# A change to a kernel

A Trainium2 kernel in raw Bass. Each change is traced through the code before it is run; then its result is given, and at the end why.

## The inputs

From the reference program:

~~~python
D_MODEL = 1024
BATCH = 1
SEQ = 1024
DEPTH = 1
D_MIX = D_MODEL
ROPE_THETA = 500000.0
Q_BLOCK = 128
NSA_HEADS = 8
NSA_KV_GROUPS = 2
NSA_HPG = NSA_HEADS // NSA_KV_GROUPS
NSA_HEAD_DIM = 64
NSA_ROPE_DIM = NSA_HEAD_DIM // 4
CMP_BLOCK = 32
CMP_STRIDE = 16
CMP_HIDDEN = 4 * NSA_HEAD_DIM
SLC_BLOCK = 64
SLC_TOPK = 16
WINDOW = 512
FORCE_SCORE = 1e9
MLA_HEADS = 8
MLA_NOPE_DIM = 64
MLA_ROPE_DIM = 32
MLA_V_DIM = 64
MLA_Q_RANK = 384
MLA_KV_RANK = 256
D_FF = 2816
ALPHA = (2.0 * DEPTH) ** 0.25
BETA = (8.0 * DEPTH) ** -0.25
N_MOD = 9
EPS = 1e-5
NSA_Q = NSA_HEADS * NSA_HEAD_DIM
NSA_KV = NSA_KV_GROUPS * NSA_HEAD_DIM
NSA_GATE = 3 * NSA_HEADS
IN_SIZES = [NSA_Q] + [NSA_KV] * 6 + [NSA_GATE, MLA_Q_RANK, MLA_KV_RANK, MLA_ROPE_DIM]
D_IN = sum(IN_SIZES)
kernel_name = "hymba_nsa_mla_macaron_deepnorm_adaln"
_drawn_inputs = setup_inputs
def setup_inputs(seed: int = 0) -> dict:
    key = jax.random.key(seed)
    ks = jax.random.split(key, 24)
    n = lambda k, shape, s: jax.random.normal(k, shape, jnp.float32) * s
    L = DEPTH
    return {
        "x": n(ks[0], (BATCH, SEQ, D_MODEL), 1.0),
        "c": n(ks[1], (BATCH, D_MODEL), 1.0),
        "w_ada": n(ks[2], (L, D_MODEL, N_MOD * D_MODEL), 0.25 * D_MODEL ** -0.5),
        "b_ada": n(ks[3], (L, N_MOD * D_MODEL), 0.01),
        "ln_g": 1.0 + n(ks[4], (L, 3, D_MODEL), 0.02),
        "ln_b": n(ks[5], (L, 3, D_MODEL), 0.02),
        "ffn1_wg": n(ks[6], (L, D_MODEL, D_FF), D_MODEL ** -0.5),
        "ffn1_wu": n(ks[7], (L, D_MODEL, D_FF), D_MODEL ** -0.5),
        "ffn1_wd": n(ks[8], (L, D_FF, D_MODEL), BETA * D_FF ** -0.5),
        "w_in": n(ks[9], (L, D_MODEL, D_IN), D_MODEL ** -0.5),
        "cmp_k_pos": n(ks[10], (L, CMP_BLOCK, NSA_HEAD_DIM), 0.02),
        "cmp_k_w1": n(ks[11], (L, CMP_BLOCK * NSA_HEAD_DIM, CMP_HIDDEN), (CMP_BLOCK * NSA_HEAD_DIM) ** -0.5),
        "cmp_k_w2": n(ks[12], (L, CMP_HIDDEN, NSA_HEAD_DIM), CMP_HIDDEN ** -0.5),
        "cmp_v_pos": n(ks[13], (L, CMP_BLOCK, NSA_HEAD_DIM), 0.02),
        "cmp_v_w1": n(ks[14], (L, CMP_BLOCK * NSA_HEAD_DIM, CMP_HIDDEN), (CMP_BLOCK * NSA_HEAD_DIM) ** -0.5),
        "cmp_v_w2": n(ks[15], (L, CMP_HIDDEN, NSA_HEAD_DIM), CMP_HIDDEN ** -0.5),
        "mla_q_norm": 1.0 + n(ks[16], (L, MLA_Q_RANK), 0.02),
        "mla_kv_norm": 1.0 + n(ks[17], (L, MLA_KV_RANK), 0.02),
        "mla_w_uq": n(ks[18], (L, MLA_Q_RANK, MLA_HEADS * (MLA_NOPE_DIM + MLA_ROPE_DIM)), MLA_Q_RANK ** -0.5),
        "mla_w_ukv": n(ks[19], (L, MLA_KV_RANK, MLA_HEADS * (MLA_NOPE_DIM + MLA_V_DIM)), MLA_KV_RANK ** -0.5),
        "w_out": n(ks[20], (L, D_MIX, D_MODEL), BETA * D_MIX ** -0.5),
        "ffn2_wg": n(ks[21], (L, D_MODEL, D_FF), D_MODEL ** -0.5),
        "ffn2_wu": n(ks[22], (L, D_MODEL, D_FF), D_MODEL ** -0.5),
        "ffn2_wd": n(ks[23], (L, D_FF, D_MODEL), BETA * D_FF ** -0.5),
    }
def setup_inputs(seed=0):
    import zlib
    import numpy as np
    out = dict(_drawn_inputs(seed))
    spreads = {}
    factors = {'b_ada': 7.767,
     'cmp_k_pos': 50.813,
     'cmp_k_w1': 3.713,
     'cmp_k_w2': 3.694,
     'cmp_v_pos': 64.0,
     'mla_q_norm': 8.0,
     'mla_kv_norm': 8.0}
    for name, (base, spread) in spreads.items():
        noise = np.random.default_rng([zlib.crc32(name.encode()), seed]).standard_normal(out[name].shape)
        drawn = base * np.exp(spread * noise) if base else spread * noise
        out[name] = __import__('jax').numpy.asarray(drawn.astype(out[name].dtype))
    for name, factor in factors.items():
        out[name] = (out[name] * factor).astype(out[name].dtype)
    return out
~~~

## The kernel

This version passes the check below. Parts that the changes do not touch are left out, as marked.

~~~python
from contextlib import ExitStack
import concourse.bass as bass
from concourse import mybir
F32 = mybir.dt.float32
F32R = mybir.dt.float32r
ALU = mybir.AluOpType
ACT = mybir.ActivationFunctionType
AX = mybir.AxisListType.X
P = 128
HALF = 512
T = 1024
D = 1024
TT = T // P
DC = D // P
D_FF = 2816
FC = D_FF // P
N_MOD = 9
EARLY = 2
LATE = N_MOD - EARLY
ALPHA = 2.0 ** 0.25
EPS = 1e-5
HD = 64
# ... lines 23 to 33 left out
COL_KR = COL_CKV + KV_RANK
ROPE_N = 16
ROPE_M = 32
D_IN = COL_KR + ROPE_M
LATENTS = ((COL_CQ, Q_RANK), (COL_CKV, KV_RANK))
MD = HD + ROPE_M
COL_QM = HEADS * HD
# ... lines 41 to 52 left out
class Scope:
    finished = []
    def __init__(self, nc, stage, side="left"):
        self.nc, self.stage, self.side, self.stack, self.sems = nc, stage, side, ExitStack(), []
# ... lines 57 to 59 left out
    def __exit__(self, *a):
        Scope.finished += self.sems
        return self.stack.__exit__(*a)
    def sb(self, name, shape, dt=F32):
        return self.stack.enter_context(self.nc.sbuf_tensor(f"{self.stage}_{name}", shape, dt, side=self.side))
    def ps(self, name, shape):
        return self.stack.enter_context(self.nc.psum_tensor(f"{self.stage}_{name}", shape, F32))
    def sem(self, name):
        self.sems.append(self.nc.alloc_semaphore(f"{self.stage}_{name}"))
        return self.sems[-1]
    def block(self):
        return self.stack.enter_context(self.nc.Block())
def constants(nc, ident, ones):
    with Scope(nc, "const") as s:
        filled = s.sem("filled")
        block = s.block()
        @block.gpsimd
        def _(pool):
            pool.memset(ones[:, :], 1.0)
            pool.memset(ident[:, :], 0.0).then_inc(filled, 1)
            pool.wait_ge(filled, 1)
            pool.affine_select(out=ident[:, :], in_=ident[:, :], compare_op=ALU.not_equal, fill=1.0,
                               base=0, pattern=[[-1, P]], channel_multiplier=1)
def column_sums(pe, ones, part, vectors, cols, done):
    for at, n in enumerate(vectors):
        for cc in range(DC):
            last = pe.matmul(cols[:, at, cc:cc + 1], part[:, n, cc * P:(cc + 1) * P], ones[:, 0:1], start=True, stop=True)
    last.then_inc(done, 1)
def row_sums(pe, ones, part, vectors, rows, done):
    for at, n in enumerate(vectors):
        for h in range(2):
# ... lines 91 to 105 stand in the diff
        block = s.block()
        w_src = w_ada[0].rearrange("(p k) n -> p k n", k=DC)
        b_src = b_ada.rearrange("l (v n) -> l v n", n=D)
        @block.sync
        def _(sp):
# ... lines 111 to 129 stand in the diff
            pool.memset(part_late[:, :, :], 0.0).then_inc(zeroed, 1)
        @block.scalar
        def _(act):
            act.wait_ge(c_in, 16)
            act.activation(silu_c[:, :], c_col[:, :], ACT.Silu).then_inc(silu_done, 1)
            act.wait_ge(norm_turned, 1)
            act.activation(norm_cols[:, :, :, :].rearrange("p a n c -> p (a n c)"), norm_ps[:, :], ACT.Copy)
            act.wait_ge(summed, 1)
            act.activation(shift[:, 0, :], cols[:, 0, :], ACT.Identity)
            act.activation(scale[:, 0, :], cols[:, 1, :], ACT.Identity, bias=ones[:, 0:1])
        @block.vector
        def _(dve):
            dve.wait_ge(silu_done, 1)
            dve.wait_ge(b_in, 32)
            def weigh(v):
                for k in range(DC):
                    dve.wait_ge(w_in[k], v * 16 + 16)
# ... lines 147 to 153 stand in the diff
        @block.tensor
        def _(pe):
            pe.wait_ge(norm_in, 32)
            pe.transpose(norm_ps[:, :], norm_rows[:, :], ident[0:2 * 3 * DC, 0:2 * 3 * DC]).then_inc(norm_turned, 1)
            pe.wait_ge(w_used, EARLY * DC)
            column_sums(pe, ones, part, (0, 1), cols, summed)
class Turn:
    SLOTS = 4
    def __init__(self, s, banks, units, ident):
        self.banks, self.units, self.ident = banks, units, ident
        self.u = s.sb("u", [P, self.SLOTS, HALF])
        self.tp = s.ps("tp", [P, banks, HALF])
        self.turned, self.placed, self.lo_done = s.sem("turned"), s.sem("placed"), s.sem("lo_done")
        self.hi_act, self.hi_dve = s.sem("hi_act"), s.sem("hi_dve")
        plain = units[0][3] is None
# ... lines 169 to 173 left out
    def pe(self, pe, m):
        if m >= self.banks:
            pe.wait_ge(self.bank_read, m - self.banks + 1)
        for i, tile in enumerate(self.units[m][0]):
            t = pe.transpose(self.bank(m)[:, i * P:(i + 1) * P], tile, self.ident[:, :])
        t.then_inc(self.turned, 1)
    def act(self, act, m):
        tiles, hi, lo, scale, shift = self.units[m]
        u = self.u[:, m % self.SLOTS, :]
        act.wait_ge(self.turned, m + 1)
        if scale is None:
# ... lines 185 to 188 left out
        if shift is None:
            act.activation(u, self.bank(m), ACT.Copy, scale=scale).then_inc(self.placed, 1)
        else:
            act.activation(u, self.bank(m), ACT.Identity, scale=scale, bias=shift).then_inc(self.placed, 1)
# ... lines 193 to 195 left out
    def dve(self, dve, m):
        tiles, hi, lo, scale, shift = self.units[m]
        u = self.bank(m) if scale is None else self.u[:, m % self.SLOTS, :]
        if self.by_act[m]:
            dve.wait_ge(self.hi_act, self.made[m])
        else:
            dve.wait_ge(self.placed, m + 1)
            dve.tensor_copy(hi, u).then_inc(self.hi_dve, 1)
            dve.wait_ge(self.hi_dve, self.made[m])
        dve.tensor_tensor(lo, u, hi.bitcast(F32), ALU.subtract).then_inc(self.lo_done, 1)
def row_units(x, scale, shift, u_hi, u_lo):
    units = []
    for h in range(2):
        for c in range(DC):
            cols = slice(h * HALF, (h + 1) * HALF)
# ... lines 211 to 217 stand in the diff
        @block.sync
        def _(sp):
            ahead(sp)
            if reload is not None:
                for i in range(TT):
                    sp.dma_start(reload[0][:, i, :], reload[1][i * P:(i + 1) * P, :]).then_inc(reload[2], 16)
# ... lines 224 to 229 stand in the diff
            for m in range(len(turn.units)):
                turn.act(act, m)
        @block.vector
        def _(dve):
            for m in range(len(turn.units)):
                turn.dve(dve, m)
class Residual:
    def __init__(self, s, norm_rows):
        self.norm_rows = norm_rows
        self.ticks = s.sem("ticks")
        if norm_rows is not None:
            self.gain, self.offset = s.sb("gain", [P, D]), s.sb("offset", [P, D])
            self.rows_in = s.sem("rows_in")
    def load(self, sp):
        if self.norm_rows is not None:
            for place, rows in zip((self.gain, self.offset), self.norm_rows):
                sp.dma_start(place[:, :], rows.to_broadcast([P, D])).then_inc(self.rows_in, 16)
    def grow(self, dve, x_sb, i):
        x = x_sb[:, i, :]
        if self.norm_rows is None:
# ... lines 250 to 256 left out
    def ends(self, i):
        return i + 1 if self.norm_rows is None else 2 * i + 2
LATE_TILES = DC // 2
class HiddenWeights:
    def __init__(self, s, wg, wu, wd):
        self.raw = {k: s.sb(f"w{k}_raw", [P, DC, P]) for k in "gud"}
        self.landed = {k: s.sem(f"w{k}_landed") for k in "gud"}
        self.src = {k: a[0].rearrange("(c p) n -> p c n", p=P) for k, a in (("g", wg), ("u", wu))}
        self.src["d"] = wd[0].rearrange("(f p) n -> f p n", p=P)
    def load(self, sp, k, f):
        if k == "d":
            at = self.src["d"][bass.ts(f, 1)].rearrange("a p n -> p (a n)")
            sp.dma_start(self.raw["d"][:, :, :].rearrange("p c n -> p (c n)"), at).then_inc(self.landed["d"], 16)
        else:
            sp.dma_start(self.raw[k][:, :, :], self.src[k][:, :, bass.ts(f, P)]).then_inc(self.landed[k], 16)
    def ahead(self, sp):
        for k in "gud":
            self.load(sp, k, 0)
def swiglu(nc, stage, weights, gate_dram, x_sb, u_hi, u_lo, norm_rows=None, late=None):
    with Scope(nc, stage) as s:
        raw, landed = weights.raw, weights.landed
        hi = {k: s.sb(f"w{k}_hi", [P, DC, P], F32R) for k in "gud"}
        lo = {k: s.sb(f"w{k}_lo", [P, DC, P], F32R) for k in "gud"}
        wd_gated = s.sb("wd_gated", [P, D])
        gate = s.sb("gate", [P, D])
# ... lines 282 to 295 left out
        if late is not None:
            w_ada, silu_c, ones, part_late = late
            gate_summed = s.sem("gate_summed")
            ada = s.sb("ada", [P, 2, D])
            ada_in, weighed = [s.sem(f"ada_in{n}") for n in range(2)], s.sem("weighed")
            ada_src = w_ada[0].rearrange("(p k) n -> p k n", k=DC)
            parts = part_late[:, :, :].rearrange("p v n -> p (v n)")
        block = s.block()
# ... lines 304 to 312 left out
        def late_steps(eng, one, rest):
            if late is None:
# ... lines 315 to 320 left out
            if rest is not None:
# ... lines 322 to 331 left out
        def _(sp):
            def load(f):
                for k in "gud":
                    sp.wait_ge(gated if k == "d" else split[k], f)
                    weights.load(sp, k, f)
            if gate_dram is not None:
                sp.dma_start(gate[:, :], gate_dram.to_broadcast([P, D])).then_inc(gate_in, 16)
            residual.load(sp)
            load(1)
            with sp.Fori(2, FC) as f:
                load(f)
        @block.gpsimd
        def _(pool):
            def bring(f, parity):
                if isinstance(f, int):
                    for k in range(DC if f == 0 else 0):
                        if k >= 2:
                            pool.wait_ge(weighed, k - 1)
                        pool.dma_start(ada[:, k % 2, :], ada_src[:, k, EARLY * D:(EARLY + 1) * D]).then_inc(ada_in[k % 2], 16)
                    return
                for j in range(LATE_TILES):
                    pool.wait_ge(weighed, f * LATE_TILES + (j - 1))
                    at = ada_src[:, parity * LATE_TILES + j, bass.ds(EARLY * D + (f - parity) * (D // 2), D)]
                    pool.dma_start(ada[:, j % 2, :], at).then_inc(ada_in[j % 2], 16)
            if late is not None:
                late_steps(pool, bring, None)
        @block.scalar
        def _(act):
# ... lines 360 to 368 left out
            def step(f, parity):
                act.wait_ge(landed["u"], f * 16 + 16)
# ... lines 371 to 377 left out
                if not_last(f):
                    act.wait_ge(landed["g"], f * 16 + 32)
# ... lines 380 to 384 left out
            act.wait_ge(landed["g"], 16)
# ... lines 386 to 393 left out
        def _(dve):
# ... lines 395 to 397 left out
            def gate_down(f):
                dve.wait_ge(landed["d"], f * 16 + 16)
# ... lines 400 to 423 left out
            def weigh_gate():
                for k in range(DC):
# ... lines 426 to 428 left out
                    dve.scalar_tensor_tensor(out=part_late[:, 0, :], in0=ada[:, k % 2, :], scalar=silu_c[:, k:k + 1],
                                             in1=part_late[:, 0, :], op0=ALU.mult, op1=ALU.add).then_inc(weighed, 1)
            def weigh(f, parity, tiles):
                acc = parts[:, bass.ds((f - parity) * (D // 2), D)]
# ... lines 433 to 516 left out
class Normalise:
    def __init__(self, s, x_sb):
        self.x_sb = x_sb
# ... lines 520 to 531 left out
    def statistics(self, dve, i):
        for h in range(2):
            dve.bn_stats(self.stats[:, i, h, :], self.x_sb[:, i, h * HALF:(h + 1) * HALF]).then_inc(self.halved, 1)
# ... lines 535 to 549 left out
    def apply(self, act, i):
# ... lines 551 to 554 left out
        act.activation(x, x, ACT.Identity, scale=self.rstd[:, i:i + 1], bias=self.minus_mean[:, i:i + 1]).then_inc(self.normed, 1)
def norm_turn(nc, stage, x_sb, n, norm_cols, shift, scale, ident, u_hi, u_lo, ahead, late=None):
    with Scope(nc, stage) as s:
# ... lines 558 to 561 left out
        if late is not None:
            ones, part_late, gate_dram, shifts, scales = late
            gate = s.sb("gate", [P, 2, D])
            cols = s.ps("cols", [P, 4, DC])
            rows = s.ps("rows", [P, 2, D])
# ... lines 567 to 569 left out
        block = s.block()
        @block.sync
        def _(sp):
            ahead(sp)
            if late is not None:
                sp.wait_ge(gate_made, 2)
                sp.dma_start(gate_dram.unsqueeze(0), gate[0:1, :, :]).then_inc(gate_out, 16)
                sp.wait_ge(gate_out, 16)
        @block.tensor
        def _(pe):
            if late is not None:
                column_sums(pe, ones, part_late, (1, 2, 4, 5), cols, cols_summed)
            for half in range(2):
                pe.wait_ge(norm.normed, (half + 1) * TT // 2)
                for m in range(half * DC, (half + 1) * DC):
                    turn.pe(pe, m)
                if half == 0 and late is not None:
                    row_sums(pe, ones, part_late, (3, 6), rows, rows_summed)
        @block.scalar
        def _(act):
            norm.root(act, 0)
            for i in range(TT):
                norm.apply(act, i)
                if i == 2 and late is not None:
                    act.wait_ge(cols_summed, 1)
                    for m in range(2):
                        act.activation(shifts[:, m + 1, :], cols[:, 2 * m, :], ACT.Identity).then_inc(cols_out, 1)
                        act.activation(scales[:, m + 1, :], cols[:, 2 * m + 1, :], ACT.Identity, bias=ones[:, 0:1]).then_inc(cols_out, 1)
# ... lines 598 to 601 left out
            for m in range(TT // 2, len(turn.units)):
                turn.act(act, m)
                if m == TT and late is not None:
                    act.wait_ge(rows_summed, 1)
                    for n, part in enumerate((1.0, 0.5)):
                        act.activation(gate[0:1, n, :], rows[0:1, n, :], ACT.Copy, scale=part, bias=part).then_inc(gate_made, 1)
        @block.vector
        def _(dve):
            norm.begin(dve)
            for i in range(TT):
                norm.factor(dve, i)
                if i == 3:
                    if late is not None:
                        dve.wait_ge(cols_out, 4)
                    dve.tensor_tensor(gain[:, :], norm_cols[:, 0, n, :], scale, ALU.mult).then_inc(folded, 1)
                    dve.tensor_tensor(offset[:, :], norm_cols[:, 1, n, :], scale, ALU.mult).then_inc(offset_scaled, 1)
                    dve.wait_ge(offset_scaled, 1)
                    dve.tensor_tensor(offset[:, :], offset[:, :], shift, ALU.add).then_inc(folded, 1)
                if i >= TT // 2 + 1:
                    turn.dve(dve, i - TT // 2 - 1)
            for m in range(TT // 2 - 1, len(turn.units)):
                turn.dve(dve, m)
def norm_out(nc, stage, x_sb, g_dram, b_dram, out_dram):
    with Scope(nc, stage) as s:
# ... lines 626 to 629 left out
        block = s.block()
        @block.sync
        def _(sp):
            sp.dma_start(g_row[:, :], g_dram.to_broadcast([P, D])).then_inc(rows_in, 16)
            sp.dma_start(b_row[:, :], b_dram.to_broadcast([P, D])).then_inc(rows_in, 16)
            for i in range(TT):
                sp.wait_ge(shifted, i + 1)
                sp.dma_start(out_dram[0, i * P:(i + 1) * P, :], x_sb[:, i, :]).then_inc(stored, 16)
            sp.wait_ge(stored, 16 * TT)
        @block.scalar
        def _(act):
            norm.root(act, 0)
            for i in range(TT):
                norm.apply(act, i)
        @block.vector
        def _(dve):
            def scale_tile(i):
                if i == 0:
                    dve.wait_ge(rows_in, 32)
                dve.wait_ge(norm.normed, i + 1)
                dve.tensor_tensor(x_sb[:, i, :], x_sb[:, i, :], g_row[:, :], ALU.mult).then_inc(scaled, 1)
            norm.begin(dve)
            for i in range(TT):
                norm.factor(dve, i)
                if i:
                    scale_tile(i - 1)
            scale_tile(TT - 1)
        @block.gpsimd
        def _(pool):
            pool.wait_ge(rows_in, 32)
            for i in range(TT):
                pool.wait_ge(scaled, i + 1)
                pool.tensor_tensor(x_sb[:, i, :], x_sb[:, i, :], b_row[:, :], ALU.add).then_inc(shifted, 1)
class Chunks:
    SLOTS = 4
    def __init__(self, s, w_dram, width, gate_dram=None):
        self.width, self.gate_dram = width, gate_dram
        self.raw = s.sb("w_raw", [P, self.SLOTS, width])
        self.landed = [s.sem(f"w_landed{k}") for k in range(self.SLOTS)]
# ... lines 669 to 672 left out
    def load(self, sp, n, c):
        k = c % self.SLOTS
        sp.dma_start(self.raw[:, k, :], self.src[:, c, bass.ds(n * self.width, self.width)]).then_inc(self.landed[k], 16)
    def ahead(self, sp):
# ... lines 677 to 680 left out
def project(nc, stage, chunks, blocks, u_hi, u_lo, out, out_in=None, beside=None):
    slots, width, gated_too = chunks.SLOTS, chunks.width, chunks.gate_dram is not None
    raw, landed = chunks.raw, chunks.landed
    with Scope(nc, stage) as s:
        hi = s.sb("w_hi", [P, slots, width], F32R)
        lo = s.sb("w_lo", [P, slots, width], F32R)
        if beside is not None:
            x_sb, norm_rows, x_dram, x_out, table = beside
            residual = Residual(s, norm_rows)
            rope = RopeSparse(s)
        acc = s.ps("acc", [P, TT, HALF])
        gated, hi_ready, split = s.sem("gated"), s.sem("hi_ready"), s.sem("split")
        used, row_done, taken = s.sem("used"), s.sem("row_done"), s.sem("taken")
        block = s.block()
# ... lines 695 to 722 left out
        def _(sp):
            def load(n, first=0):
                for c in range(first, DC):
                    sp.wait_ge(split, n * DC + c - slots + 1)
                    chunks.load(sp, n, c)
            load(0, slots)
            if beside is not None:
                residual.load(sp)
                for i in range(TT):
                    sp.wait_ge(residual.ticks, residual.ends(i))
                    sp.dma_start(x_dram[i * P:(i + 1) * P, :], x_sb[:, i, :]).then_inc(x_out, 16)
            steps(sp, load, True)
            if beside is not None:
                sp.wait_ge(x_out, 16 * TT)
        @block.scalar
        def _(act):
            def make_hi(n, c):
                k = c % slots
                if not gated_too:
                    act.wait_ge(landed[k], (n * 2 + c // slots) * 16 + 16)
# ... lines 743 to 757 left out
        def _(dve):
            def make_lo(n, c):
                k = c % slots
                if gated_too:
                    dve.wait_ge(landed[k], (n * 2 + c // slots) * 16 + 16)
# ... lines 763 to 774 left out
            def take(n):
                if gated_too:
                    if n == 0:
                        dve.wait_ge(*out_in)
                    for i in range(TT):
                        dve.wait_ge(row_done, n * TT + i + 1)
                        at = out[:, i, bass.ds(n * width, width)]
                        dve.tensor_tensor(at, at, acc[:, i, 0:width], ALU.add).then_inc(taken, 1)
# ... lines 783 to 788 left out
        def _(pe):
            def one(n):
                for c in range(DC):
                    pe.wait_ge(split, n * DC + c + 1)
                    for i in range(TT):
                        if c == 0 and later(n, 0):
                            pe.wait_ge(taken, (n - 1) * TT + i + 1)
                        for m, (u, w) in enumerate(((u_hi, hi), (u_hi, lo), (u_lo, hi))):
                            last = pe.matmul(acc[:, i, 0:width], u[:, c, i * P:(i + 1) * P], w[:, c % slots, :],
                                             start=(c == 0 and m == 0), stop=(c == DC - 1 and m == 2))
                        if c == DC - 1:
                            last.then_inc(row_done, 1)
                    if c < DC - 1:
                        last.then_inc(used, 1)
            steps(pe, one)
def rope_rows(eng, at, heads, half, cos, sin, tmp, ticks):
    sem, n = ticks
# ... lines 806 to 823 left out
        half = ROPE_N // 2
# ... lines 825 to 834 left out
        half = ROPE_M // 2
# ... lines 836 to 839 left out
def sparse_inputs(nc, stage, h, table, gates, ident, pos, w1, w2, k_hi, k_lo, v, kc_hi, kc_lo, vc, rstd):
    with Scope(nc, stage) as s:
# ... lines 842 to 859 left out
        w_in, w2_in, pos_in, padded = [s.sem(f"w_in{n}") for n in range(2)], s.sem("w2_in"), s.sem("pos_in"), s.sem("padded")
# ... lines 861 to 864 left out
        block = s.block()
# ... lines 866 to 869 left out
        def _(sp):
            for kv in range(2):
                sp.dma_start(w1_sb[:, kv, :, :], w1[kv][0].rearrange("(a p) n -> p a n", p=P)).then_inc(w_in[kv], 16)
                if kv == 0:
                    with nc.allow_non_contiguous_dma(reason="two small tables of positions, their dimension on partitions"):
                        for n in range(2):
                            sp.dma_start(pos_sb[:, n, :], pos[n][0].rearrange("(a j) d -> (j d) a", j=2)).then_inc(pos_in, 16)
                for twice in range(2):
                    sp.dma_start(w2_sb[:, kv, :, twice * HD:(twice + 1) * HD],
                                 w2[kv][0].rearrange("(m p) d -> p m d", p=P)).then_inc(w2_in, 16)
        @block.tensor
        def _(pe):
# ... lines 882 to 889 left out
            for kv in range(2):
                pe.wait_ge(w_in[kv], 16)
# ... lines 892 to 912 left out
        def _(pool):
            pool.memset(blocks[:, :, :, :, N_CMP:CMP_PAD], 0.0).then_inc(padded, 1)
            for i in range(TT):
                rope.tile(pool, h, table, i)
        @block.scalar
        def _(act):
# ... lines 919 to 930 left out
            for br in range(2):
                for g in range(GROUPS):
                    rows = h[:, :, col_v[br] + g * HD:col_v[br] + (g + 1) * HD]
                    act.activation(v[:, br, g, :, 0:HD], rows, ACT.Copy).then_inc(v_hi_done, 1)
# ... lines 935 to 944 left out
            for n, (col, rank) in enumerate(LATENTS):
                act.activation(root[:, n, :], sums[:, n, :], ACT.Sqrt, scale=1.0 / rank, bias=eps[:, 0:1]).then_inc(rooted, 1)
# ... lines 947 to 955 left out
        def _(dve):
# ... lines 957 to 972 left out
            for n, (br, g) in enumerate((br, g) for br in range(2) for g in range(GROUPS)):
                dve.wait_ge(v_hi_done, n + 1)
                rows = h[:, :, col_v[br] + g * HD:col_v[br] + (g + 1) * HD]
# ... lines 976 to 983 left out
def masks(nc, stage, ident, ident_r, causal, window, compressed):
    with Scope(nc, stage) as s:
        width = 2 * P + TT * CMP_PAD
        m = s.sb("m", [P, width])
        zeroed, cut, copied = s.sem("zeroed"), s.sem("cut"), s.sem("copied")
        block = s.block()
        @block.gpsimd
        def _(pool):
            pool.memset(m[:, :], 0.0).then_inc(zeroed, 1)
            pool.wait_ge(zeroed, 1)
            pool.affine_select(out=m[:, 0:P], in_=m[:, 0:P], compare_op=ALU.is_ge, fill=MASKED, base=0,
                               pattern=[[-1, P]], channel_multiplier=1).then_inc(cut, 1)
            pool.affine_select(out=m[:, P:2 * P], in_=m[:, P:2 * P], compare_op=ALU.is_gt, fill=MASKED, base=0,
                               pattern=[[1, P]], channel_multiplier=-1).then_inc(cut, 1)
            last = m[:, 2 * P:width].rearrange("p (i n) -> p i n", n=CMP_PAD)
            pool.affine_select(out=last, in_=last, compare_op=ALU.is_ge, fill=MASKED, base=1 - CMP_BLOCK,
                               pattern=[[P, TT], [-CMP_STRIDE, CMP_PAD]], channel_multiplier=1).then_inc(cut, 1)
        @block.vector
        def _(dve):
            dve.tensor_copy(ident_r[:, :], ident[:, :])
            dve.wait_ge(cut, 3)
            dve.tensor_copy(causal[:, :], m[:, 0:P])
            dve.tensor_copy(window[:, :], m[:, P:2 * P])
            dve.tensor_copy(compressed[:, :, :], m[:, 2 * P:width].rearrange("p (i n) -> p i n", n=CMP_PAD))
class LatentWeights:
# ... lines 1009 to 1015 left out
    def ahead(self, sp):
# ... lines 1017 to 1019 left out
        with self.nc.allow_non_contiguous_dma(reason="two norms' gains, one column each chunk"):
            for place, row in ((self.gain[:, 0:q_chunks], self.q_norm), (self.gain[:, q_chunks:], self.kv_norm)):
                sp.dma_start(place, row[0].rearrange("(c p) -> p c", p=P)).then_inc(self.gain_in, 16)
def latent_inputs(nc, stage, h, table, ident, weights, q_hi, q_lo, kv_hi, kv_lo, ukv_hi, ukv_lo, v):
    with Scope(nc, stage) as s:
# ... lines 1025 to 1044 left out
        block = s.block()
# ... lines 1046 to 1051 left out
        def _(act):
            for kind, n in order:
                if kind == "w":
                    raw, hi, lo, c, landed = chunks[n]
                    act.wait_ge(landed, 16)
                    act.activation(hi[:, c, :], raw[:, c, :], ACT.Copy).then_inc(hi_ready, 1)
                elif kind == "u":
                    if n == 0:
                        act.wait_ge(weights.gain_in, 32)
                    turn.act(act, n)
                else:
                    act.wait_ge(v_done, n + 1)
                    act.activation(v[:, :, n, 0:HD], v_ps[:, n % 3, :].rearrange("p (h d) -> p h d", d=HD), ACT.Copy).then_inc(v_hi_done, 1)
            for n in range(2 * TT):
                i, e = divmod(n, 2)
                act.wait_ge(q_done, n + 1)
                at = h[:, i, COL_QM + e * half_q:COL_QM + (e + 1) * half_q]
                act.activation(at, q_ps[:, n % 3, 0:half_q], ACT.Copy, scale=MLA_SCALE).then_inc(q_taken, 1)
        @block.vector
        def _(dve):
            for kind, n in order:
                if kind == "w":
                    raw, hi, lo, c, landed = chunks[n]
                    dve.wait_ge(hi_ready, n + 1)
                    dve.tensor_tensor(lo[:, c, :], raw[:, c, :], hi[:, c, :].bitcast(F32), ALU.subtract).then_inc(split, 1)
                elif kind == "u":
                    turn.dve(dve, n)
                else:
                    dve.wait_ge(v_hi_done, n + 1)
                    dve.tensor_tensor(v[:, :, n, HD:2 * HD], v_ps[:, n % 3, :].rearrange("p (h d) -> p h d", d=HD),
                                      v[:, :, n, 0:HD].bitcast(F32), ALU.subtract).then_inc(v_lo_done, 1)
            for i in range(TT):
                dve.wait_ge(q_taken, 2 * (i + 1))
                rope.tile(dve, h, table, i)
        @block.tensor
        def _(pe):
# ... lines 1088 to 1090 left out
            for i in range(TT):
# ... lines 1092 to 1097 left out
                rows = slice(i * P, (i + 1) * P)
# ... lines 1099 to 1131 left out
        self.before = before
# ... lines 1133 to 1137 left out
def attend(nc, stage, units, staging, ident, ident_r, slots, lead, burst, early, ahead=None, beside=None):
# ... lines 1139 to 1161 left out
        for k, block in enumerate(u.blocks):
# ... lines 1163 to 1195 left out
    with Scope(nc, stage) as s:
# ... lines 1197 to 1213 left out
        block = s.block()
        bank_of = lambda step: ring[:, ring_no[step] % RING, :] if step in ring_no else None
        @block.sync
        def _(sp):
            if ahead is not None:
                ahead(sp)
        @block.tensor
        def _(pe):
            for step in steps:
# ... lines 1223 to 1229 left out
                elif kind == "score":
                    m = score_no[step]
                    pe.wait_ge(ring_free, ring_no[[x for x in steps if x[0] == "stage" and x[1] <= n][-1]] + 1)
# ... lines 1233 to 1302 left out
        def _(dve):
            guards = 0
            for step in steps:
# ... lines 1306 to 1311 left out
                elif kind == "score":
# ... lines 1313 to 1315 left out
                    if min(u.widths) == max(u.widths):
                        rows = scores[:, m % 2, 0:u.together * (u.columns(1).start or T)]
                        rows = rows.rearrange("p (r c) -> p r c", r=u.together)[:, :, 0:u.widths[0]]
# ... lines 1319 to 1371 left out
def sparse_attention(nc, stage, h, k_hi, k_lo, v, kc_hi, kc_lo, vc, gates, ident, ident_r, causal, window, compressed,
                     rstd, ahead):
    with Scope(nc, stage) as s:
        q = s.sb("q", [P, 2, HPG, P], F32R)
        class Staging:
            def places(self, t, side):
                for odd in range(2):
                    own, other = slice(odd * HD, (odd + 1) * HD), slice((1 - odd) * HD, (2 - odd) * HD)
                    rows = side[own, 0:2 * P].rearrange("p (a n) -> p a n", a=2)
                    yield rows, q[own, t % 2, odd::2, :], q[other, t % 2, odd::2, :]
            def pe(self, pe, t, side):
                g, i = divmod(t, TT)
                for pair in range(2):
                    col = COL_Q + (g * HPG + 2 * pair) * HD
                    last = pe.transpose(side[:, pair * P:(pair + 1) * P], h[:, i, col:col + P], ident[:, :])
                return last
            def act(self, act, t, side):
                for rows, hi, lo in self.places(t, side):
                    last = act.activation(hi, rows, ACT.Copy, scale=NSA_SCALE)
                return last
            def dve(self, dve, t, side):
                for rows, hi, lo in self.places(t, side):
                    last = dve.scalar_tensor_tensor(out=lo, in0=rows, scalar=NSA_SCALE, in1=hi.bitcast(F32),
# ... lines 1395 to 1425 left out
        attend(nc, stage + "a", units, Staging(), ident, ident_r, 3, lead=4 * T, burst=1, early=1, ahead=ahead,
               beside=scale_latents)
def latent_attention(nc, stage, h, kv_hi, kv_lo, ukv_hi, ukv_lo, v, ident, ident_r, causal):
    with Scope(nc, stage) as s:
# ... lines 1430 to 1433 left out
        class Staging:
            def pe(self, pe, what, side):
# ... lines 1436 to 1442 left out
                for r in range(4):
                    if what[0] == "q":
                        _, head, half = what
                        rows = h[:, 4 * half + r, COL_QM + head * MD:COL_QM + (head + 1) * MD]
                    else:
                        rows = h[:, 4 * what[1] + r, COL_KR - HD:COL_KR + ROPE_M]
                    last = pe.transpose(side[0:MD, r * P:(r + 1) * P], rows, ident[:, :])
                return last
            def places(self, what, side):
# ... lines 1452 to 1454 left out
                cols = slice(what[-1] * HALF, (what[-1] + 1) * HALF)
# ... lines 1456 to 1459 left out
            def act(self, act, what, side):
                for rows, hi, lo in self.places(what, side):
                    last = act.activation(hi, rows, ACT.Copy)
                return last
            def dve(self, dve, what, side):
                for rows, hi, lo in self.places(what, side):
                    last = dve.tensor_tensor(lo, rows, hi.bitcast(F32), ALU.subtract)
                return last
        def unit(head, half):
            blocks = list(range(4 * half + 4))
            b = head % 2
            col = COL_QM + head * HD
            out = h[:, 4 * half:4 * half + 4, col:col + HD]
            def key_of(r, c0, w):
                rows = slice(r * P, (r + 1) * P)
                hi, lo = q_hi[0:MD, half, rows], q_lo[0:MD, half, rows]
                return [(hi, k_hi[0:MD, b, c0:c0 + w]), (hi, k_lo[0:MD, b, c0:c0 + w]), (lo, k_hi[0:MD, b, c0:c0 + w])]
            before = [("k", head, half), ("q", head, half)]
            if head == 0:
                before = [("r", half)] + before
            widths = [(4 * half + r + 1) * P for r in range(4)]
            return Unit(blocks, P, lambda j: max(0, j - 4 * half), key_of, widths,
# ... lines 1482 to 1496 stand in the diff
    Scope.finished = []
def layer(nc, x, c, w_ada, b_ada, ln_g, ln_b, ffn1_wg, ffn1_wu, ffn1_wd, w_in, cmp_k_pos, cmp_k_w1, cmp_k_w2,
          cmp_v_pos, cmp_v_w1, cmp_v_w2, mla_q_norm, mla_kv_norm, mla_w_uq, mla_w_ukv, w_out, ffn2_wg, ffn2_wu,
          ffn2_wd, rope_table, out):
    Scope.finished = []
    gate_dram = nc.dram_tensor("gate_rows", [2, D], F32, kind="Internal").ap()
    x_dram = nc.dram_tensor("x_rows", [T, D], F32, kind="Internal").ap()
    norm_rows = lambda n: (ln_g[0, n:n + 1, :], ln_b[0, n:n + 1, :])
    with Scope(nc, "all") as a:
        ident = a.sb("ident", [P, P])
        ones = a.sb("ones", [P, P])
        ident_r = a.sb("ident_r", [P, P], F32R)
        causal = a.sb("causal", [P, P], F32R)
        window = a.sb("window", [P, P], F32R)
        compressed = a.sb("compressed", [P, TT, CMP_PAD], F32R)
        table = a.sb("table", [P, TT, ROPE_N + ROPE_M])
        gates = a.sb("gates", [P, TT, N_GATE])
        shift = a.sb("shift", [P, 3, DC])
# ... lines 1515 to 1537 stand in the diff
                              chunks.ahead, late=(ones, part_late, gate_dram, shift, scale))
                h = h_alive.enter_context(Scope(nc, "h")).sb("h", [P, TT, D_IN])
                project(nc, "in", chunks, 4, u_hi, u_lo, h, beside=(x_sb, norm_rows(0), x_dram, x_out, table))
            clear_semaphores(nc)
            latent_in = Scope(nc, "latent_w", side="right")
            latent_in.__enter__()
            latent_weights = LatentWeights(nc, latent_in, mla_w_uq, mla_w_ukv, mla_q_norm, mla_kv_norm)
            with Scope(nc, "sparse") as b:
                k_hi = b.sb("k_hi", [P, 2, GROUPS, T], F32R)
                k_lo = b.sb("k_lo", [P, 2, GROUPS, T], F32R)
                v = b.sb("v", [P, 2, GROUPS, TT, P], F32R)
                kc_hi = b.sb("kc_hi", [P, GROUPS, CMP_PAD], F32R)
                kc_lo = b.sb("kc_lo", [P, GROUPS, CMP_PAD], F32R)
                vc = b.sb("vc", [P, GROUPS, P], F32R)
                rstd = b.sb("rstd", [P, 2, TT])
                sparse_inputs(nc, "sparse_in", h, table, gates, ident, (cmp_k_pos, cmp_v_pos), (cmp_k_w1, cmp_v_w1),
                              (cmp_k_w2, cmp_v_w2), k_hi, k_lo, v, kc_hi, kc_lo, vc, rstd)
                sparse_attention(nc, "nsa", h, k_hi, k_lo, v, kc_hi, kc_lo, vc, gates, ident, ident_r, causal, window,
                                 compressed, rstd, latent_weights.ahead)
            with Scope(nc, "latent") as b:
# ... lines 1558 to 1562 left out
                with Scope(nc, "queries") as t:
                    q_hi = t.sb("q_hi", [P, 3, T], F32R)
                    q_lo = t.sb("q_lo", [P, 3, T], F32R)
                    latent_inputs(nc, "latent_in", h, table, ident, latent_weights, q_hi, q_lo, kv_hi, kv_lo, ukv_hi,
                                  ukv_lo, v)
                latent_in.__exit__(None, None, None)
                latent_attention(nc, "mla", h, kv_hi, kv_lo, ukv_hi, ukv_lo, v, ident, ident_r, causal)
            clear_semaphores(nc)
            r = Scope(nc, "mix_out", side="right")
            r.__enter__()
            x_sb = r.sb("x", [P, TT, D])
            u_hi = r.sb("u_hi", [P, DC, T], F32R)
            u_lo = r.sb("u_lo", [P, DC, T], F32R)
            x_back = r.sem("x_back")
            chunks_in = Scope(nc, "w_out", side="right")
            chunks_in.__enter__()
            chunks = Chunks(chunks_in, w_out[0], HALF, gate_dram[0:1, :])
            modulated_transpose(nc, "turn3", h, None, None, ident, u_hi, u_lo, chunks.ahead, (x_sb, x_dram, x_back))
        project(nc, "out", chunks, 2, u_hi, u_lo, x_sb, (x_back, 16 * TT))
        chunks_in.__exit__(None, None, None)
        with Scope(nc, "ffn2") as w:
            weights = HiddenWeights(w, ffn2_wg, ffn2_wu, ffn2_wd)
            norm_turn(nc, "norm2", x_sb, 1, norm_cols, shift[:, 2, :], scale[:, 2, :], ident, u_hi, u_lo, weights.ahead)
            swiglu(nc, "glu2", weights, gate_dram[1:2, :], x_sb, u_hi, u_lo, norm_rows(1))
        norm_out(nc, "norm3", x_sb, *norm_rows(2), out)
        r.__exit__(None, None, None)
INPUTS = ("x", "c", "w_ada", "b_ada", "ln_g", "ln_b", "ffn1_wg", "ffn1_wu", "ffn1_wd", "w_in", "cmp_k_pos", "cmp_k_w1",
# ... lines 1590 to 1595 left out
        half = width // 2
# ... lines 1597 to 1600 left out
def kernel(**inputs):
# ... lines 1602 to 1608 left out
    out = nc.dram_tensor("out_x", (1, T, D), F32, kind="ExternalOutput").ap()
# ... lines 1610 to 1612 left out
~~~

## The check

Each version is built for the chip and then run in the instruction-level simulator with its race detector on. The run must end, and the outputs must be finite and agree with the reference within bounds. A version can fail by a data race, a semaphore race, a deadlock, NaN or inf, wrong values, a read of memory that it has not written, or a refusal by the build. The simulator fills memory that was never written with NaN and refuses most reads of bytes that still belong to an earlier tile.

## Change 1, to the kernel above

~~~diff
--- before.py
+++ after.py
@@ -91,15 +91,16 @@
             last = pe.matmul(rows[0:1, at, h * HALF:(h + 1) * HALF], ones[:, 0:1],
                              part[:, n, h * HALF:(h + 1) * HALF], start=True, stop=True)
     last.then_inc(done, 1)
-def modulation(nc, c, w_ada, b_ada, ln_g, ln_b, x, ident, ones, x_sb, silu_c, part_late, norm_cols, shift, scale):
+def modulation(nc, c, w_ada, b_ada, ln_g, ln_b, x, ident, ones, x_sb, silu_c, part_late, norm_cols, shift, scale,
+               rope_table, table, x_in):
     with Scope(nc, "mod") as s:
         c_col = s.sb("c_col", [P, DC])
-        w = s.sb("w", [P, DC, D])
+        w = s.sb("w", [P, EARLY, DC, D])
         part = s.sb("part", [P, EARLY, D])
         norm_rows = s.sb("norm_rows", [2 * 3 * DC, P])
         cols = s.ps("cols", [P, 2, DC])
         norm_ps = s.ps("norm_ps", [P, 2 * 3 * DC])
-        x_in, c_in, b_in, w_in = s.sem("x_in"), s.sem("c_in"), s.sem("b_in"), [s.sem(f"w_in{k}") for k in range(DC)]
+        c_in, b_in, table_in, w_in = s.sem("c_in"), s.sem("b_in"), s.sem("table_in"), [s.sem(f"w_in{k}") for k in range(DC)]
         zeroed, silu_done, w_used = s.sem("zeroed"), s.sem("silu_done"), s.sem("w_used")
         summed = s.sem("summed")
         norm_in, norm_turned = s.sem("norm_in"), s.sem("norm_turned")
@@ -111,19 +112,18 @@
             sp.dma_start(c_col[:, :], c.rearrange("b (p k) -> (b p) k", k=DC)).then_inc(c_in, 16)
             for n, rows_dram in enumerate((ln_g, ln_b)):
                 sp.dma_start(norm_rows[n * 3 * DC:(n + 1) * 3 * DC, :], rows_dram[0].rearrange("n (c p) -> (n c) p", p=P)).then_inc(norm_in, 16)
-            def load(v):
+            for v in range(EARLY):
                 for k in range(DC):
-                    if v:
-                        sp.wait_ge(w_used, (v - 1) * DC + k + 1)
-                    sp.dma_start(w[:, k, :], w_src[:, k, v * D:(v + 1) * D]).then_inc(w_in[k], 16)
-            load(0)
-            sp.wait_ge(zeroed, 1)
-            sp.dma_start(part[0:1, :, :], b_src[:, 0:EARLY, :]).then_inc(b_in, 16)
-            sp.dma_start(part_late[0:1, :, :], b_src[:, EARLY:N_MOD, :]).then_inc(b_in, 16)
-            for v in range(1, EARLY):
-                load(v)
-            sp.dma_start(x_sb[:, :, :], x[0].rearrange("(i p) d -> p i d", p=P)).then_inc(x_in, 16)
-            sp.wait_ge(x_in, 16)
+                    sp.dma_start(w[:, v, k, :], w_src[:, k, v * D:(v + 1) * D]).then_inc(w_in[k], 16)
+                    if v == 0 and k == 2:
+                        sp.wait_ge(zeroed, 1)
+                        sp.dma_start(part[0:1, :, :], b_src[:, 0:EARLY, :]).then_inc(b_in, 16)
+                        sp.dma_start(part_late[0:1, :, :], b_src[:, EARLY:N_MOD, :]).then_inc(b_in, 16)
+            sp.dma_start(table[:, :, :], rope_table.rearrange("(i p) d -> p i d", p=P)).then_inc(table_in, 16)
+            for half in range(2):
+                tiles = slice(half * TT // 2, (half + 1) * TT // 2)
+                sp.dma_start(x_sb[:, tiles, :], x[0].rearrange("(i p) d -> p i d", p=P)[:, tiles, :]).then_inc(x_in, 16)
+            sp.wait_ge(table_in, 16)
         @block.gpsimd
         def _(pool):
             pool.memset(part[:, :, :], 0.0)
@@ -147,7 +147,7 @@
                     if v or k:
                         dve.wait_ge(w_used, v * DC + k)
                     acc = part[:, v, :]
-                    dve.scalar_tensor_tensor(out=acc, in0=w[:, k, :], scalar=silu_c[:, k:k + 1], in1=acc,
+                    dve.scalar_tensor_tensor(out=acc, in0=w[:, v, k, :], scalar=silu_c[:, k:k + 1], in1=acc,
                                              op0=ALU.mult, op1=ALU.add).then_inc(w_used, 1)
             for v in range(EARLY):
                 weigh(v)
@@ -211,7 +211,7 @@
             units.append(([x[:, 4 * h + i, c * P:(c + 1) * P] for i in range(4)], u_hi[:, c, cols], u_lo[:, c, cols],
                           None if scale is None else scale[:, c:c + 1], None if scale is None else shift[:, c:c + 1]))
     return units
-def modulated_transpose(nc, stage, x_sb, shift, scale, ident, u_hi, u_lo, ahead, reload=None):
+def modulated_transpose(nc, stage, x_sb, shift, scale, ident, u_hi, u_lo, ahead, reload=None, arrives=None):
     with Scope(nc, stage) as s:
         turn = Turn(s, 6, row_units(x_sb, scale, shift, u_hi, u_lo), ident)
         block = s.block()
@@ -224,6 +224,8 @@
         @block.tensor
         def _(pe):
             for m in range(len(turn.units)):
+                if arrives is not None and m % DC == 0:
+                    pe.wait_ge(arrives, 16 * (m // DC + 1))
                 turn.pe(pe, m)
         @block.scalar
         def _(act):
@@ -1482,15 +1484,6 @@
                         lambda r: [((4 * half + r) * P, causal[:, :])], lambda j: v[:, head, j, :], out, False, None, before)
         units = [unit(head, half) for head in range(HEADS) for half in range(2)]
         attend(nc, stage + "a", units, Staging(), ident, ident_r, 2, lead=4 * T, burst=9, early=1)
-def load_rows(nc, stage, pairs):
-    with Scope(nc, stage) as s:
-        landed = s.sem("landed")
-        block = s.block()
-        @block.sync
-        def _(sp):
-            for place, rows in pairs:
-                sp.dma_start(place, rows.rearrange("(i p) d -> p i d", p=P)).then_inc(landed, 16)
-            sp.wait_ge(landed, 16 * len(pairs))
 def clear_semaphores(nc):
     nc.clear_and_free_semaphores(Scope.finished)
     nc.all_engine_barrier()
@@ -1515,23 +1508,22 @@
         scale = a.sb("scale", [P, 3, DC])
         silu_c = a.sb("silu_c", [P, DC])
         norm_cols = a.sb("norm_cols", [P, 2, 3, DC])
-        x_out = a.sem("x_out")
+        x_in, x_out = a.sem("x_in"), a.sem("x_out")
         constants(nc, ident, ones)
         masks(nc, "masks", ident, ident_r, causal, window, compressed)
-        load_rows(nc, "tables", [(table[:, :, :], rope_table)])
         with ExitStack() as h_alive:
             with Scope(nc, "mix_in", side="right") as r:
                 x_sb = r.sb("x", [P, TT, D])
                 with Scope(nc, "late") as t:
                     part_late = t.sb("part_late", [P, LATE, D])
                     modulation(nc, c, w_ada, b_ada, ln_g, ln_b, x, ident, ones, x_sb, silu_c, part_late, norm_cols, shift,
-                               scale)
+                               scale, rope_table, table, x_in)
                     u_hi = r.sb("u_hi", [P, DC, T], F32R)
                     u_lo = r.sb("u_lo", [P, DC, T], F32R)
                     with Scope(nc, "ffn1") as w:
                         weights = HiddenWeights(w, ffn1_wg, ffn1_wu, ffn1_wd)
                         modulated_transpose(nc, "turn1", x_sb, shift[:, 0, :], scale[:, 0, :], ident, u_hi, u_lo,
-                                            weights.ahead)
+                                            weights.ahead, arrives=x_in)
                         swiglu(nc, "glu1", weights, None, x_sb, u_hi, u_lo, late=(w_ada, silu_c, ones, part_late))
                     chunks = Chunks(r, w_in[0], D_IN // 4)
                     norm_turn(nc, "norm1", x_sb, 0, norm_cols, shift[:, 1, :], scale[:, 1, :], ident, u_hi, u_lo,
~~~

### Trace

1. The hunks, in order.
 - `modulation` signature and allocations: `w` becomes `[P, EARLY, DC, D]`, `x_in` becomes a parameter, and `table_in` is new.
 - SP queue of `modulation`: 16 weight loads with no `w_used` wait, bias loads moved inside after k = 2, a table load, and `x_sb` in two halves on `x_in`. The final wait is on `table_in` only.
 - `weigh`: reads `w[:, v, k, :]`.
 - `modulated_transpose`: new argument `arrives`, with a PE wait at m = 0 and m = 8.
 - `load_rows` is removed.
 - `layer`: `x_in` is allocated in scope "all", the "tables" stage is dropped, and new arguments are passed.

2. Space. `w` is 2·8·1024·4 = 65536 bytes per partition, 32768 more than before. Beside it stand `x_sb` 32768, `part_late` 28672 and `part` 8192, which makes 135168 bytes. The visible constants add well under 10 KiB. `u_hi` and `u_lo` are allocated only after `mod` closes. The total stays far from the roughly 208 KiB limit, so space closes.

3. Weight destinations. The loads write `w[:, v, k, :]`, shape [128, 1024], from `w_src[:, k, v*D:(v+1)*D]`, also [128, 1024]. (v, k) runs (0,0)…(0,7), (1,0)…(1,7), giving 16 distinct regions of 4 KiB per partition. No buffer is reused, so the removed `sp.wait_ge(w_used, ...)` no longer protects any bytes. The write-after-read question closes by the added dimension.

4. The removed wait had a second effect. In the old code, for v = 1 and k = 0, SP waited `w_used >= 1`. That increment comes from the first `scalar_tensor_tensor`, which follows `dve.wait_ge(w_in[0], 16)`. The second load on `w_in[0]` was therefore issued only after the first load's 16 increments had been seen. The same holds at k = 7: the wait was `w_used >= 8`. What orders the two loads on each `w_in[k]` now?

5. By hand for k = 0: SP issues load (0,0) with `.then_inc(w_in[0], 16)`, then (0,1) and (0,2), waits `zeroed >= 1`, issues two bias loads, then (0,3)…(0,7), then load (1,0) on `w_in[0]` again. The only wait between them is on `zeroed`, a Pool memset count. It says nothing about a DMA. For k = 3 and k = 7 not even that wait lies between (0,k) and (1,k).

6. The consumer: `dve.wait_ge(w_in[k], v * 16 + 16)` gives 16 for v = 0. The Trainium skill's page "DMA: Bandwidth & Descriptors" says that up to 16 engines post their increments independently, and that two DMAs in flight on one semaphore can satisfy a wait before the earlier one has fully landed. It also says completion is not FIFO per issuing engine. For example, 15 increments of load (0,0) and 1 of load (1,0) reach 16 with one engine's share of `w[:, 0, 0, :]` missing. Does issue spacing close this? Seven other loads stand between the pair, but spacing is only timing. Does `dve.wait_ge(b_in, 32)` close it? That covers the two bias loads only. Does `silu_done` close it? It follows `c_in`, a different load. Nothing orders load (1,k) after the wait at 16. The v = 0 wait can be met by different increments, for all eight k. The v = 1 wait at 32 needs both loads and is sound.

7. Bias loads. `pool` clears `part` and then `part_late` before `zeroed` rises, as the printed last memset shows. SP waits for `zeroed` before both bias writes, and each has its own region. `dve.wait_ge(b_in, 32)` is the complete total. Pool does not depend on SP in the printed lines, so no cycle appears.

8. Table. The load has the same rearranged source and [128, 8, 48] shape as the removed stage. `sp.wait_ge(table_in, 16)` is the sole increment's full count, before the block ends. Readers of `table` come in `project` and later, so the removed `load_rows` leaves no uncovered reader.

9. `x_sb` halves. `half = 0` gives tiles 0:4 and `half = 1` gives 4:8, so the destinations are disjoint. `row_units` has h outer and c inner: m = 0..7 read tiles 0..3 and m = 8..15 read tiles 4..7. PE waits `arrives >= 16` at m = 0 and 32 at m = 8. The indices match, but both DMAs are issued back to back on the one semaphore `x_in`. The wait at 16 can be made up of both halves' increments, with tiles 0..3 incomplete. The wait at 32 is complete. If the `mod` block ended only after all DMAs had landed, this would be harmless; its final wait is on `table_in`, and that page gives no order between DMAs. This is a second instance of the same fault.

10. Later readers of `x_sb`. ACT and DVE in turn1 read PSUM produced by PE. `swiglu` updates `x_sb` in a following block, after PE has passed 32. The lifetime of `x_in` is that of scope "all", so it is not in `Scope.finished` when `clear_semaphores` runs, and it starts at zero. `turn3` passes no `arrives`, so its PE path is unchanged and relies on `h` alone.

11. DVE operands. `w[:, v, k, :]` is an SBUF fp32 row with partition dimension 0, step 1 and 1024 elements, like `acc`. The accumulation is still ordered by `dve.wait_ge(w_used, v * DC + k)`: 1 at (0,1), 8 at (1,0) and 15 at (1,7). Sixteen increments in total reach `w_used = EARLY * DC`, which PE expects. This closes.

12. Weighing. Space, shapes, indices and deadlock all close. The earliest fault is `dve.wait_ge(w_in[0], 16)`, which increments from loads (0,0) and (1,0) can jointly meet. `x_in` at 16 repeats it in the next stage. The same gap could also appear as a data race on `w` or as stale weights, but its direct form is two unordered increments of one semaphore with a partial wait. A semaphore race is the forecast. The remaining doubt is whether the detector treats DMAs of one queue as ordered.

Verdict before the run: it fails with a semaphore race (chance of passing: 14 in 100).

### Result

The version failed with a semaphore race.

~~~text
SemaphoreRace: SP (I-121) increments semaphore 109:mod_w_in0 from 16 to 32 and is not ordered after DVE (I-151)'s wait for it >= 16, which can be met by SP (I-110) (incremented it to 16) and also by this update: on hardware the wait may pass after either.
~~~

## Trying a fix

Steps 4 to 6 found it: SP's load (1,0), I-121, takes `mod_w_in0` from 16 to 32, unordered after DVE I-151's wait for 16, meant for load (0,0), I-110. Each load needs its own count. Step 9's `x_in` needs the same cure.

~~~diff
--- before.py
+++ after.py
@@ -101,5 +101,6 @@
         cols = s.ps("cols", [P, 2, DC])
         norm_ps = s.ps("norm_ps", [P, 2 * 3 * DC])
-        c_in, b_in, table_in, w_in = s.sem("c_in"), s.sem("b_in"), s.sem("table_in"), [s.sem(f"w_in{k}") for k in range(DC)]
+        c_in, b_in, table_in = s.sem("c_in"), s.sem("b_in"), s.sem("table_in")
+        w_in = [s.sem(f"w_in{k}") for k in range(EARLY * DC)]
         zeroed, silu_done, w_used = s.sem("zeroed"), s.sem("silu_done"), s.sem("w_used")
         summed = s.sem("summed")
@@ -115,5 +116,5 @@
             for v in range(EARLY):
                 for k in range(DC):
-                    sp.dma_start(w[:, v, k, :], w_src[:, k, v * D:(v + 1) * D]).then_inc(w_in[k], 16)
+                    sp.dma_start(w[:, v, k, :], w_src[:, k, v * D:(v + 1) * D]).then_inc(w_in[v * DC + k], 16)
                     if v == 0 and k == 2:
                         sp.wait_ge(zeroed, 1)
@@ -123,5 +124,5 @@
             for half in range(2):
                 tiles = slice(half * TT // 2, (half + 1) * TT // 2)
-                sp.dma_start(x_sb[:, tiles, :], x[0].rearrange("(i p) d -> p i d", p=P)[:, tiles, :]).then_inc(x_in, 16)
+                sp.dma_start(x_sb[:, tiles, :], x[0].rearrange("(i p) d -> p i d", p=P)[:, tiles, :]).then_inc(x_in[half], 16)
             sp.wait_ge(table_in, 16)
         @block.gpsimd
@@ -144,5 +145,5 @@
             def weigh(v):
                 for k in range(DC):
-                    dve.wait_ge(w_in[k], v * 16 + 16)
+                    dve.wait_ge(w_in[v * DC + k], 16)
                     if v or k:
                         dve.wait_ge(w_used, v * DC + k)
@@ -226,5 +227,5 @@
             for m in range(len(turn.units)):
                 if arrives is not None and m % DC == 0:
-                    pe.wait_ge(arrives, 16 * (m // DC + 1))
+                    pe.wait_ge(arrives[m // DC], 16)
                 turn.pe(pe, m)
         @block.scalar
@@ -1509,5 +1510,5 @@
         silu_c = a.sb("silu_c", [P, DC])
         norm_cols = a.sb("norm_cols", [P, 2, 3, DC])
-        x_in, x_out = a.sem("x_in"), a.sem("x_out")
+        x_in, x_out = [a.sem(f"x_in{n}") for n in range(2)], a.sem("x_out")
         constants(nc, ident, ones)
         masks(nc, "masks", ident, ident_r, causal, window, compressed)
~~~

Each of the 16 weight loads and both halves of `x_sb` now has its own semaphore, and every wait for 16 needs one load's full count. No wait is added to SP, so no cycle arises. Nine more semaphores stay allocated until the first clear; `mod_w_in0` stands at 109 of 256, so they likely fit. What remains is a later fault hidden by the first, perhaps around `x_sb` still landing across the block's end. Chance of passing: 88 in 100.

The patched version passed the check.

The pass bears out separate semaphores for the 16 weight loads and the two `x_sb` halves. No run tested the `x_in` hunk alone, and no version was run on a chip. The patch cures the fault and gives up nine semaphores, but no overlap.

"Each load needs its own count" is too strong: an SP wait for the first load's full count would also do. "Nine more semaphores stay allocated until the first clear" holds for eight; the extra `x_in` belongs to scope "all".

## Why change 1 failed

An increment that can meet a wait races when it is ordered neither after the wait nor after the increments counted. The message names the wait, and between I-110 and I-121 SP waits only on `zeroed`, which orders neither. `sp.wait_ge(w_used, ...)` gave that order before. The Trainium skill's page "DMA: Bandwidth & Descriptors" supports the rule: two in-flight DMAs on one semaphore were observed on trn2 to leave stale partitions. A chip can therefore read an incomplete `w[:, 0, 0, :]`; this kernel was not run there.

The trace in hindsight. The forecast was right. Steps 4 to 6 decided it: the lost `w_used` wait, then the wait at 16. The result settles step 12's doubt for this case: the queue alone does not order the increments of its two DMAs on `mod_w_in0`.

Step 6, false: "Seven other loads stand between the pair". For its k = 0 example, seven weight loads and two bias loads do, nine in all.

Step 10, false: "ACT and DVE in turn1 read PSUM". With a scale given, `Turn.dve` reads `self.u`, in SBUF.

Step 2's constants include `CMP_PAD`, whose value is left out.

Step 9's second fault, `x_in` at 16, was not reported. The patched version lacks it: `x_in[half]` and `arrives[m // DC]` give each half its own semaphore.

To carry over. When a buffer is widened and its reuse wait dropped, check whether that wait also held back a second DMA on the same semaphore until the consumer's wait for the first had passed, or until the first had reached its full count.
